# A change to a kernel

A Trainium2 kernel in Tile. Each change is traced through the code before it is run; then its result is given, and at the end why.

## The reference

~~~python
import jax, jax.numpy as jnp
from jax import lax
import numpy as np
D_MODEL = 1024
BATCH = 1
SEQ = 1024
DEPTH = 2
CHUNK = 64
HEAD_DIM = 64
ATT_HEADS = 6
ATT_WIDTH = ATT_HEADS * HEAD_DIM
ATT_LEFT_CHUNKS = 8
ATT_BAND = (ATT_LEFT_CHUNKS + 1) * CHUNK
REL_CLIP = 128
CONV_WIDTH = D_MODEL // 4
CONV_KERNEL = 31
RET_HEADS = 6
RET_WIDTH = RET_HEADS * HEAD_DIM
D_MIX = ATT_WIDTH + CONV_WIDTH + RET_WIDTH
D_IN = 3 * ATT_WIDTH + 2 * CONV_WIDTH + 4 * RET_WIDTH
SPLITS = (ATT_WIDTH, 2 * ATT_WIDTH, 3 * ATT_WIDTH,
          3 * ATT_WIDTH + 2 * CONV_WIDTH,
          3 * ATT_WIDTH + 2 * CONV_WIDTH + RET_WIDTH,
          3 * ATT_WIDTH + 2 * CONV_WIDTH + 2 * RET_WIDTH,
          3 * ATT_WIDTH + 2 * CONV_WIDTH + 3 * RET_WIDTH)
D_FF = 4 * D_MODEL
ROPE_BASE = 10000.0
EPS = 1e-6
NEG_INF = -1e30
kernel_name = "hybrid_chunk_attn_conv_retention_encoder"
def rms_norm(x, g):
    xf = x.astype(jnp.float32)
    y = xf * lax.rsqrt(jnp.mean(xf * xf, axis=-1, keepdims=True) + EPS)
    return (y * g.astype(jnp.float32)).astype(x.dtype)
def layer_norm(x):
    xf = x.astype(jnp.float32)
    mu = jnp.mean(xf, axis=-1, keepdims=True)
    var = jnp.mean(jnp.square(xf - mu), axis=-1, keepdims=True)
    return (xf - mu) * lax.rsqrt(var + EPS)
def chunk_attention(q, k, v, rel_bias):
    b, s, _ = q.shape
    nc = s // CHUNK
    shp = (b, nc, CHUNK, ATT_HEADS, HEAD_DIM)
    q = q.reshape(shp) * (HEAD_DIM ** -0.5)
    k = k.reshape(shp)
    v = v.reshape(shp)
    pad = ((0, 0), (ATT_LEFT_CHUNKS, 0), (0, 0), (0, 0), (0, 0))
    kp, vp = jnp.pad(k, pad), jnp.pad(v, pad)
    band_idx = jnp.arange(nc)[:, None] + jnp.arange(ATT_LEFT_CHUNKS + 1)[None, :]
    kb = kp[:, band_idx].reshape(b, nc, ATT_BAND, ATT_HEADS, HEAD_DIM)
    vb = vp[:, band_idx].reshape(b, nc, ATT_BAND, ATT_HEADS, HEAD_DIM)
    scores = jnp.einsum('bnqhd,bnkhd->bnhqk', q, kb).astype(jnp.float32)
    qpos = jnp.arange(CHUNK)
    kpos = jnp.arange(ATT_BAND)
    rel = qpos[:, None] + ATT_LEFT_CHUNKS * CHUNK - kpos[None, :]
    rel_idx = jnp.clip(rel, -REL_CLIP, REL_CLIP) + REL_CLIP
    bias = rel_bias[:, rel_idx].astype(jnp.float32)
    key_chunk = jnp.arange(nc)[:, None] + (kpos // CHUNK)[None, :] - ATT_LEFT_CHUNKS
    valid = key_chunk >= 0
    scores = jnp.where(valid[None, :, None, None, :], scores + bias[None, None], NEG_INF)
    p = jax.nn.softmax(scores, axis=-1).astype(v.dtype)
    o = jnp.einsum('bnhqk,bnkhd->bnqhd', p, vb)
    return o.reshape(b, s, ATT_WIDTH)
def conv_module(u, conv_w, conv_b, ln_g, ln_b):
    a, gate = jnp.split(u, 2, axis=-1)
    y = a * jax.nn.sigmoid(gate)
    y = jnp.pad(y, ((0, 0), (CONV_KERNEL - 1, 0), (0, 0)))
    y = lax.conv_general_dilated(y, conv_w[:, None, :], (1,), 'VALID',
                                 dimension_numbers=('NWC', 'WIO', 'NWC'),
                                 feature_group_count=CONV_WIDTH) + conv_b
    y = layer_norm(y) * ln_g.astype(jnp.float32) + ln_b.astype(jnp.float32)
    return jax.nn.silu(y).astype(u.dtype)
def rotary(x, pos):
    half = HEAD_DIM // 2
    inv = 1.0 / (ROPE_BASE ** jnp.linspace(0.0, 1.0, half, dtype=jnp.float32))
    ang = pos[:, None] * inv[None, :]
    cos = jnp.cos(ang)[None, :, None, :]
    sin = jnp.sin(ang)[None, :, None, :]
    x1 = x[..., :half].astype(jnp.float32)
    x2 = x[..., half:].astype(jnp.float32)
    out = jnp.concatenate([x1 * cos - x2 * sin, x2 * cos + x1 * sin], axis=-1)
    return out.astype(x.dtype)
def retention(q, k, v, g):
    b, s, _ = q.shape
    nc = s // CHUNK
    dt = q.dtype
    pos = jnp.arange(s, dtype=jnp.float32)
    q = rotary(q.reshape(b, s, RET_HEADS, HEAD_DIM), pos)
    k = rotary(k.reshape(b, s, RET_HEADS, HEAD_DIM), pos) * (HEAD_DIM ** -0.5)
    shp = (b, nc, CHUNK, RET_HEADS, HEAD_DIM)
    qc, kc, vc = q.reshape(shp), k.reshape(shp), v.reshape(shp)
    log_g = jnp.log1p(-(2.0 ** (-5.0 - jnp.arange(RET_HEADS, dtype=jnp.float32))))
    idx = jnp.arange(CHUNK, dtype=jnp.float32)
    diff = idx[:, None] - idx[None, :]
    intra = jnp.where(diff >= 0, jnp.exp(jnp.maximum(diff, 0.0) * log_g[:, None, None]), 0.0)
    xi = jnp.exp((idx + 1.0)[None, :] * log_g[:, None]).astype(dt)
    zeta = jnp.exp((CHUNK - 1.0 - idx)[None, :] * log_g[:, None]).astype(dt)
    gamma_c = jnp.exp(CHUNK * log_g).astype(dt)
    sc = jnp.einsum('bnihd,bnjhd->bnhij', qc, kc) * intra.astype(dt)
    y_intra = jnp.einsum('bnhij,bnjhe->bnihe', sc, vc)
    kv = jnp.einsum('bnjhd,hj,bnjhe->nbhde', kc, zeta, vc)
    def step(state, kv_n):
        return state * gamma_c[None, :, None, None] + kv_n, state
    _, state_prev = lax.scan(step, jnp.zeros_like(kv[0]), kv)
    y_cross = jnp.einsum('bnihd,hi,nbhde->bnihe', qc, xi, state_prev)
    y = (y_intra + y_cross).reshape(b, s, RET_HEADS, HEAD_DIM)
    y = layer_norm(y).reshape(b, s, RET_WIDTH)
    return (jax.nn.silu(g.astype(jnp.float32)) * y).astype(dt)
def hybrid_layer(x, g_mix_pre, g_mix_post, g_mlp_pre, g_mlp_post, w_in, rel_bias,
                 conv_w, conv_b, conv_ln_g, conv_ln_b, w_out, w_up, w_down):
    h = rms_norm(x, g_mix_pre)
    u = h @ w_in
    aq, ak, av, cu, rq, rk, rv, rg = jnp.split(u, SPLITS, axis=-1)
    y_att = chunk_attention(aq, ak, av, rel_bias)
    y_conv = conv_module(cu, conv_w, conv_b, conv_ln_g, conv_ln_b)
    y_ret = retention(rq, rk, rv, rg)
    mix = jnp.concatenate([y_att, y_conv, y_ret], axis=-1) @ w_out
    x = x + rms_norm(mix, g_mix_post)
    h = rms_norm(x, g_mlp_pre)
    f = jnp.square(jax.nn.relu(h @ w_up)) @ w_down
    return x + rms_norm(f, g_mlp_post)
def setup_inputs(seed: int = 0) -> dict:
    key = jax.random.key(seed)
    ks = jax.random.split(key, 16)
    f32 = jnp.float32
    def nrm(k, shape, scale):
        return jax.random.normal(k, shape, f32) * scale
    def gain(k, shape):
        return 1.0 + nrm(k, shape, 0.02)
    return {
        "x": nrm(ks[0], (BATCH, SEQ, D_MODEL), 1.0),
        "norm_mix_pre": gain(ks[1], (DEPTH, D_MODEL)),
        "norm_mix_post": gain(ks[2], (DEPTH, D_MODEL)),
        "norm_mlp_pre": gain(ks[3], (DEPTH, D_MODEL)),
        "norm_mlp_post": gain(ks[4], (DEPTH, D_MODEL)),
        "w_in": nrm(ks[5], (DEPTH, D_MODEL, D_IN), D_MODEL ** -0.5),
        "attn_rel_bias": nrm(ks[6], (DEPTH, ATT_HEADS, 2 * REL_CLIP + 1), 0.5),
        "conv_w": nrm(ks[7], (DEPTH, CONV_KERNEL, CONV_WIDTH), CONV_KERNEL ** -0.5),
        "conv_b": nrm(ks[8], (DEPTH, CONV_WIDTH), 0.02),
        "conv_ln_g": gain(ks[9], (DEPTH, CONV_WIDTH)),
        "conv_ln_b": nrm(ks[10], (DEPTH, CONV_WIDTH), 0.02),
        "w_out": nrm(ks[11], (DEPTH, D_MIX, D_MODEL), D_MIX ** -0.5),
        "w_up": nrm(ks[12], (DEPTH, D_MODEL, D_FF), D_MODEL ** -0.5),
        "w_down": nrm(ks[13], (DEPTH, D_FF, D_MODEL), D_FF ** -0.5),
    }
def reference(x, norm_mix_pre, norm_mix_post, norm_mlp_pre, norm_mlp_post, w_in,
              attn_rel_bias, conv_w, conv_b, conv_ln_g, conv_ln_b, w_out, w_up, w_down):
    for l in range(DEPTH):
        x = hybrid_layer(x, norm_mix_pre[l], norm_mix_post[l], norm_mlp_pre[l], norm_mlp_post[l],
                         w_in[l], attn_rel_bias[l], conv_w[l], conv_b[l], conv_ln_g[l],
                         conv_ln_b[l], w_out[l], w_up[l], w_down[l])
    return x
_drawn_inputs = setup_inputs
def setup_inputs(seed=0):
    import zlib
    import numpy as np
    out = dict(_drawn_inputs(seed))
    spreads = {}
    factors = {'norm_mlp_pre': 8.658,
     'norm_mlp_post': 10.132,
     'conv_ln_g': 10.615,
     'conv_ln_b': 10.976,
     'norm_mix_post': 2.976,
     'attn_rel_bias': 2.929}
    for name, (base, spread) in spreads.items():
        noise = np.random.default_rng([zlib.crc32(name.encode()), seed]).standard_normal(out[name].shape)
        drawn = base * np.exp(spread * noise) if base else spread * noise
        out[name] = __import__('jax').numpy.asarray(drawn.astype(out[name].dtype))
    for name, factor in factors.items():
        out[name] = (out[name] * factor).astype(out[name].dtype)
    return out
~~~

## The kernel

This version passes the check below. Parts that the changes do not touch are left out, as marked.

~~~python
from contextlib import ExitStack
import numpy as np
import concourse.bass as bass
import concourse.tile as tile
from concourse import mybir
from concourse._compat import with_exitstack
F32 = mybir.dt.float32
F32R = mybir.dt.float32r
AF = mybir.ActivationFunctionType
ALU = mybir.AluOpType
PSUM = bass.MemoryType.PSUM
DRAM = bass.MemoryType.DRAM
P = 128
S = 1024
D = 1024
NT = S // P
KT = D // P
# ... lines 18 to 23 left out
LAG = 100
LEFTS = [0, 4, 1, 5, 2, 6, 3, 7]
# ... lines 26 to 49 left out
):
    nc = tc.nc
    const = ctx.enter_context(tc.tile_pool(name="const", bufs=1))
    dram = ctx.enter_context(tc.tile_pool(name="dram", bufs=1, space=DRAM))
# ... lines 54 to 69 stand in the diff
        return banks[i]
    ring = ["d", "s", "r"]
    def dense_bank():
        ring.append(ring.pop(0))
        return bank(ring[-1])
    class Block:
        def __init__(self, pool, name, stays):
            self.pool, self.name, self.stays = pool, name, stays
# ... lines 78 to 83 stand in the diff
        return [b[:, 1024 * i:1024 * i + 1024] for i in range(2)]
    def load_const(src, shape, name):
        t = const.tile(shape, F32, name=name)
        nc.sync.dma_start(out=t, in_=src)
# ... lines 88 to 90 left out
    class Weights:
        def __init__(self, blocks):
            self.raw, self.n = quad(blocks[0].tile()), 0
            self.hi, self.lo = [[quad(b.tile(F32R)) for b in blocks[i:i + 2]] for i in (1, 3)]
        def load(self, src, ncols):
            i = self.n % 8
            self.n += 1
            raw, hi, lo = self.raw[:, i % 4, :], self.hi[i // 4][:, i % 4, :], self.lo[i // 4][:, i % 4, :]
            nc.sync.dma_start(out=raw[:, :ncols], in_=src)
            nc.scalar.copy(hi[:, :ncols], raw[:, :ncols])
            nc.vector.tensor_tensor(
                out=lo[:, :ncols], in0=raw[:, :ncols], in1=hi[:, :ncols].bitcast(F32), op=ALU.subtract
            )
            return hi, lo
# ... lines 105 to 113 left out
    def mm3(ps, a_hi, a_lo, b_hi, b_lo, first, last, more=False):
        nc.tensor.matmul(ps, lhsT=a_hi, rhs=b_hi, start=first, stop=False, skip_group_check=more)
        nc.tensor.matmul(ps, lhsT=a_hi, rhs=b_lo, start=False, stop=False, skip_group_check=more)
        nc.tensor.matmul(ps, lhsT=a_lo, rhs=b_hi, start=False, stop=last, skip_group_check=more)
    class HT:
        def __init__(self, blocks):
            self.h = [[quad(blocks[2 * i + j].tile(F32R)) for j in range(2)] for i in range(2)]
            self.l = [[quad(blocks[4 + 2 * i + j].tile(F32R)) for j in range(2)] for i in range(2)]
        def hi(self, half, k):
            return self.h[half][k // 4][:, k % 4, :]
        def lo(self, half, k):
            return self.l[half][k // 4][:, k % 4, :]
        def put(self, half, j, cs, ps):
            hi, lo = self.h[half][j][:, :, cs], self.l[half][j][:, :, cs]
            nc.scalar.copy(hi, ps)
            nc.vector.tensor_tensor(out=lo, in0=ps, in1=hi.bitcast(F32), op=ALU.subtract)
    class Quarters:
# ... lines 131 to 142 stand in the diff
        if xt is None:
            xt = epool.tile([P, D], F32, name="xt")
        n = D // parts
        for c in range(parts):
            nc.sync.dma_start(out=xt[:, c * n:(c + 1) * n], in_=x_src[t * P:(t + 1) * P, c * n:(c + 1) * n])
        return xt
    def prenorm(t, xt, h, gpre, ht, lag, parts=1):
        n = D // parts
        ss = small.tile([P, parts], F32, name=f"ss{parts}")
        for c in range(parts):
            square_sum(ss[:, c:c + 1], xt[:, c * n:(c + 1) * n], h[:, c * n:(c + 1) * n])
        if parts > 1:
            r = rstd_sum(ss)
        else:
            r = rstd_of(ss, 1, float(D), 1.0, EPS)
        for c in range(parts):
# ... lines 159 to 164 stand in the diff
                ps = bank("ot"[j]).rearrange("p (a b) -> p a b", b=P)
                for i in range(4):
                    k = 4 * j + i
                    nc.tensor.transpose(out=ps[:, i, :], in_=h[:, k * P:(k + 1) * P], identity=ident)
            ht.put(half, j, slice(tl * P, (tl + 1) * P), ps)
    def rstd_sum(ss):
        ms = small.tile([P, 1], F32, name="ms2h")
        nc.vector.tensor_scalar(out=ms, in0=ss[:, 0:1], scalar1=ss[:, 1:2], scalar2=1.0 / D,
# ... lines 173 to 177 left out
    def residual(t, xt, zs, ss, gpost, x_dst, pool=None):
        for c in range(2):
            cs = slice(c * 512, (c + 1) * 512)
# ... lines 181 to 185 left out
        for c in range(2):
            cs = slice(c * 512, (c + 1) * 512)
# ... lines 188 to 190 left out
    def load_gain(pool, src, l, name, g=None):
# ... lines 192 to 195 left out
    class Groups(dict):
        def pop(self, key):
            got = dict.pop(self, key)
            return got if isinstance(got[0], tuple) and len(got[0]) == 2 and not isinstance(got[0][1], int) else load_group(got)
# ... lines 200 to 215 left out
    def sub(eng, out, a, b):
        eng.tensor_tensor(out=out, in0=a, in1=b, op=ALU.subtract)
    def add(eng, out, a, b):
        eng.tensor_tensor(out=out, in0=a, in1=b, op=ALU.add)
    def parts_of(raw, hi, lo):
# ... lines 221 to 343 stand in the diff
        KIND = {1: 0, 2: 1, 3: 2, 4: 3, 5: 4, 6: 5, 7: 6}
        SEQ = [1, 6, 2, 5, 7, 3, 4]
        def load_f(i, g):
            b, raw = take()
            nc.sync.dma_start(out=raw.rearrange("p (g n) -> p g n", g=2),
                              in_=fd[KIND[i], 2 * g:2 * g + 2].rearrange("g p n -> p g n"))
            return b, raw
        def load_w(g, j, n):
            b, raw = take()
# ... lines 353 to 358 left out
        def product(ps, f, w, more):
            for t in range(4):
                o = ps[t // 2][:, 512 * (t % 2):512 * (t % 2) + 512]
                ts = slice(t * P, (t + 1) * P)
                for k in range(4):
                    mm3(o, f[0][:, k, ts], f[1][:, k, ts], w[0][:, k, :], w[1][:, k, :], k == 0 and not more, k == 3, more)
# ... lines 365 to 369 left out
        G, fst, wst = {}, {}, {}
        def prepare(n):
# ... lines 372 to 374 left out
            if i == 1:
                G.update({name: load_w(g, j, k) for name, j, k in (("11", 0, 0), ("12", 0, 1), ("22", 1, 1), ("21", 1, 0))})
                raw = G["11"]
# ... lines 378 to 382 left out
            elif i == 4:
                raw = G["21"]
                sub(V, raw[1], raw[1], G["t2"][1])
                give(G["t2"][0])
            else:
                raw = {2: G["21"], 5: G["11"], 7: G["12"], 3: G["22"]}[i]
            wst[n] = stage(raw[1])
            if i not in (1, 2, 6):
                give(raw[0])
            f = load_f(i, g)
            fst[n] = stage(f[1])
# ... lines 394 to 400 stand in the diff
                sets.reverse()
                first, second = sets
            ps = first if i in (1, 2, 7, 4) else second
            product(ps, fst[n][0], wst[n][0], i in (2, 3, 4))
# ... lines 405 to 413 stand in the diff
                for h in range(2):
                    add(V, halves(acc[name])[h], ps[h], halves(acc[name])[h])
            if g == NG - 1 and i == 6:
# ... lines 417 to 430 stand in the diff
            weights.__init__(wb)
            prep_in(l + 1, 0)
            prep_now(("in", l + 1, 0))
        for t in range(NT):
            cs = slice(512 * (t % 4), 512 * (t % 4) + 512)
            z = [acc[name][:, cs] for name in (("c11", "c12") if t < 4 else ("c21", "c22"))]
            xt, h = bufs[2 * (t % 4)], bufs[2 * (t % 4) + 1]
            ss = small.tile([P, 2], F32, name="sss", bufs=NT)
# ... lines 439 to 445 left out
    ht = HT(kept[0:8])
    with tc.tile_pool(name="epi0", bufs=3, reuse_waits="tile") as epool:
        for t in range(NT):
            parts = 2 if t < 2 else 1
            xt = load_x(t, x_in, epool, parts)
            if t == 0:
                gpre = load_gain(epool, g_mix_pre, 0, "gpre")
                ident = load_const(c_ident, [P, P], "ident")
# ... lines 454 to 459 left out
    sin = load_const(c_sin, [P, NT, 32], "sin")
    dec = load_const(c_dec, [P, 3, NT, 4], "dec")
# ... lines 462 to 464 left out
    nc.gpsimd.memset(far[64:P, 0:64], BIG)
    x_cur = x_in
    hblocks, wblocks = kept[0:8], kept[8:13]
# ... lines 468 to 477 stand in the diff
            z0 = {t: kT[1 + i // 2][:, 512 * (i % 2):512 * (i % 2) + 512] for i, t in enumerate(LEFTS[:4])}
            z0.update({t: vf[:, 512 * i:512 * i + 512] for i, t in enumerate(LEFTS[4:])})
            z1 = U.rearrange("p h c -> p (h c)").rearrange("p (z c) -> p z c", z=3)
            sss = [small.tile([P, 2], F32, name="sss", bufs=NT) for _ in range(NT)]
# ... lines 482 to 488 stand in the diff
                    split[t, kh] = mh, ml
                return split[t, kh]
            def out_steps(wt, c, t, z, mq, alloc, tag=None):
                ps = bank(tag) if tag else dense_bank()
                for kh in range(KT // mq):
                    mh, ml = out_split(t, kh, mq, alloc)
                    if kh + 1 < KT // mq:
                        out_split(t, kh + 1, mq, alloc)
                    split.pop((t, kh))
                    for i in range(mq):
                        k = mq * kh + i
                        yield lambda: mm3(ps, mh[:, i, :], ml[:, i, :], wt[k][0], wt[k][1], k == 0, k == KT - 1)
                nc.scalar.copy(z, ps)
                square_sum(sss[t][:, c:c + 1], ps, ps)
            mixer(tc, l, locals_=dict(
                dram=dram, small=small, ident=ident, cos=cos, sin=sin, dec=dec, tri=tri,
                far=far, rel_bias=rel_bias, conv_w=conv_w, conv_p=conv_p, mm3=mm3, rstd_of=rstd_of,
                bank=bank, dense_bank=dense_bank, groups=groups, prep_in=prep_in, prep_out=prep_out, ht=ht, mix=mix,
                mp=mp, kT=kT, V=V, U=U, out_split=out_split, out_steps=out_steps, z0=z0,
            ))
            with tc.tile_pool(name=f"oe{l}", bufs=2, reuse_waits="tile") as epool:
                gpost = load_gain(mp, g_mix_post, l, "ks0", vf[:, 2048:3072])
                gpre = load_gain(mp, g_mlp_pre, l, "ks0")
                quarters = Quarters(hblocks)
                wt = groups.pop(("out", l, 1))
                turns = ["ks1", "ks2"]
                def right_part():
# ... lines 516 to 534 stand in the diff
def mixer(tc, l, locals_):
    nc = tc.nc
    L = locals_
    dram, small, ident = L["dram"], L["small"], L["ident"]
    cos, sin, dec, tri, far = L["cos"], L["sin"], L["dec"], L["tri"], L["far"]
    mm3, rstd_of, groups, prep_in, prep_out = L["mm3"], L["rstd_of"], L["groups"], L["prep_in"], L["prep_out"]
    ht, mix, bank, dense_bank = L["ht"], L["mix"], L["bank"], L["dense_bank"]
    mp, kT, V, U = L["mp"], L["kT"], L["V"], L["U"]
    with ExitStack() as late:
        cpool = tc.alloc_tile_pool(name=f"cv{l}", bufs=2, reuse_waits="tile")
# ... lines 545 to 559 left out
        cw = mp.tile([P, 2, CK], F32, name="cw")
        nc.sync.dma_start(out=cw, in_=L["conv_w"][l])
        cp = mp.tile([P, 2, 3], F32, name="cp")
        nc.sync.dma_start(out=cp, in_=L["conv_p"][l])
        nc.vector.tensor_scalar_mul(cw, cw, 0.5)
        nc.vector.tensor_scalar_mul(cp[:, :, 1:3], cp[:, :, 1:3], 0.5)
        ypad = [cpool.tile([P, CK - 1 + S], F32, name=f"ypad{b}", bufs=1) for b in range(2)]
# ... lines 567 to 573 stand in the diff
            ps = [dense_bank() for _ in cts]
            for k in range(KT):
                for j, ct in enumerate(cts):
                    mm3(ps[j], wt[k][0][:, ct * P:(ct + 1) * P], wt[k][1][:, ct * P:(ct + 1) * P],
                        ht.hi(half, k), ht.lo(half, k), k == 0, k == KT - 1)
            return ps
        def units_N(wt, n, ts):
            ps = [dense_bank() for _ in ts]
            for k in range(KT):
                for j, t in enumerate(ts):
                    half, tl = divmod(t, 4)
# ... lines 585 to 588 left out
        def split_keys(p, src, cs):
# ... lines 590 to 593 left out
            ops = []
            for hh in range(2):
                hs, os = slice(64 * hh, 64 * hh + 64), slice(64 - 64 * hh, 128 - 64 * hh)
                ops += [
# ... lines 598 to 600 left out
                    lambda hs=hs, os=os, hh=hh: nc.vector.tensor_tensor(
                        out=klo[hs, cs], in0=src[hs, :], in1=twin[hh][hs, cs].bitcast(F32), op=ALU.subtract),
                ]
            return ops
        class Att:
            def __init__(self, p, i):
                self.p, self.i = p, i
                self.j0 = max(0, i - 4)
                self.nk = (i - self.j0 + 1) * P
# ... lines 610 to 616 stand in the diff
                    nc.scalar.copy(self.qs[hs, hh, :], q[hs, :])
                    nc.vector.tensor_tensor(out=self.qs[ls, hh, :], in0=q[hs, :],
                                            in1=self.qs[hs, hh, :].bitcast(F32), op=ALU.subtract)
# ... lines 620 to 651 left out
            def turn(self, hh, c):
                nj = self.nk // P
                b0, b1 = ((0, min(nj, 3)), (3, nj))[c]
                if b0 >= b1:
                    return
                sb = self.sb[hh]
                pps = bank("t")
                for j in range(b0, b1):
                    nc.tensor.transpose(out=pps[:, (j - b0) * P:(j - b0 + 1) * P],
                                        in_=sb[:, j * P:(j + 1) * P], identity=ident)
                (nc.vector.tensor_copy if c == hh else nc.scalar.copy)(
                    sb[:, b0 * P:b1 * P], pps[:, 0:(b1 - b0) * P])
            def values(self, hh):
# ... lines 665 to 667 left out
                if hh == 0:
                    self.o = wk.tile([P, P], F32, name="att_o", bufs=3)
                ops = bank("o")[:, 0:64]
                for j in range(nj):
                    nc.tensor.matmul(ops, lhsT=sb[:, j * P:(j + 1) * P],
                                     rhs=V[:, self.j0 + j, h * 64:(h + 1) * 64], start=j == 0, stop=j == nj - 1)
                nc.vector.tensor_scalar(out=self.o[:, 64 * hh:64 * hh + 64], in0=ops, scalar1=self.rden[hh],
                                        scalar2=None, op0=ALU.mult)
# ... lines 676 to 682 stand in the diff
            def tap(k):
                src = v4(ypad[b][:, half * 512 + k:half * 512 + k + 512])
                if k == 0:
                    nc.vector.tensor_scalar(out=acc, in0=src, scalar1=cw[:, b, 0:1], scalar2=cp[:, b, 0:1],
                                            op0=ALU.mult, op1=ALU.add)
                else:
                    nc.vector.scalar_tensor_tensor(out=acc, in0=src, scalar=cw[:, b, k:k + 1], in1=acc,
                                                   op0=ALU.mult, op1=ALU.add)
            for k in range(CK):
                steps.append(lambda k=k: tap(k))
            return steps
# ... lines 694 to 700 stand in the diff
            nc.vector.bn_aggr(mv, st)
            r = rstd_of(mv[:, 1:2], 1, 1.0, 1.0, EPS)
            buf = wk.tile([P, 640], F32, name="sb", bufs=5)
            n, z = buf[:, 0:256], buf[:, 256:512]
            nc.vector.tensor_scalar(out=n, in0=ps, scalar1=mv[:, 0:1], scalar2=r, op0=ALU.subtract, op1=ALU.mult)
            return t, n, z
        def conv_post2(t, n, z):
            ps2 = bank("o")[:, 0:256]
            for b in range(2):
                nc.tensor.transpose(out=ps2[:, b * P:(b + 1) * P], in_=n[:, b * P:(b + 1) * P], identity=ident)
            th = n
            for b in range(2):
# ... lines 713 to 719 stand in the diff
            nc.gpsimd.memset(state[p], 0.0)
        def ret_a(p, t, ps):
            qk0 = wk.tile([P, 256], F32, name="qk0", bufs=1)
            v = wk.tile([P, P], F32, name="rv", bufs=1)
            th = wk.tile([P, P], F32, name="rth", bufs=2)
            sg = th
# ... lines 726 to 757 left out
        def ret_values(p, t, qk, v, sg, qkT, sc):
# ... lines 759 to 780 left out
            for hh in range(2):
                hs = slice(64 * hh, 64 * hh + 64)
                nc.vector.scalar_tensor_tensor(out=y[:, hs], in0=y[:, hs], scalar=mv[:, hh, 0:1], in1=sg[:, hs],
                                               op0=ALU.subtract, op1=ALU.mult)
            y2 = y.rearrange("p (h d) -> p h d", h=2)
            nc.vector.tensor_tensor(out=y2, in0=y2, in1=r.unsqueeze(2).broadcast_to([P, 2, 64]), op=ALU.mult)
            return p, t, y
# ... lines 788 to 794 stand in the diff
            else:
                prep_out(l, 0)
            return groups.pop(("in", l, g))
        def v_units(wt, ts):
            for t0 in ts:
                for j, ps in enumerate(units_N(wt, 384, (t0, t0 + 1))):
                    nc.scalar.copy(V[:, t0 + j, :], ps[:, :384])
        v_units(nxt(0), (0, 2))
        wt = nxt(1)
        for half in range(2):
            for b in range(2):
                pg, pa = units_T(wt, (2 * b, 2 * b + 1), half)
                th = cpool.tile([P, 512], F32, name="gth")
# ... lines 808 to 825 left out
        wt = nxt(2)
        for half in range(2):
# ... lines 828 to 830 left out
        wt = nxt(3)
        for half in range(2):
# ... lines 833 to 836 left out
        wk = late.enter_context(tc.tile_pool(name=f"wk{l}", bufs=2, reuse_waits="tile"))
        atts = [Att(p, i) for p in range(3) for a in range(4) for i in (a, a + 4)]
        rets = [(p, t) for p in range(3) for t in range(NT)]
        N = len(rets)
        wts, parts, convs = {}, {}, {}
# ... lines 842 to 854 left out
            def step(at, fn, m, lim=N):
                if 0 <= m < lim:
                    c.append((at, lambda: fn(m)))
# ... lines 858 to 909 left out
        with tc.manual_schedule(engines={mybir.EngineType.PE}):
# ... lines 911 to 923 left out
    step = i[:, None] + P * np.arange(NT) + 1.0
# ... lines 925 to 947 left out
def kernel(**inputs):
# ... lines 949 to 959 left out
    for name in _ORDER:
        v = np.ascontiguousarray(a[name])
        arrays[f"in_{name}_dram"] = v
        args.append(nc.dram_tensor(f"in_{name}_dram", v.shape, mybir.dt.from_np(v.dtype), kind="ExternalInput").ap())
    args.append(nc.dram_tensor("out_0_dram", (S, D), F32, kind="ExternalOutput").ap())
# ... lines 965 to 968 left out
~~~

## The check

Each version is built for the chip and then run in the instruction-level simulator with its race detector on. The run must end, and the outputs must be finite and agree with the reference within bounds. A version can fail by a data race, a semaphore race, a deadlock, NaN or inf, wrong values, a read of memory that it has not written, or a refusal by the build. The simulator fills memory that was never written with NaN and refuses most reads of bytes that still belong to an earlier tile. Tile gives a tile its slot at its first write; tiles of one tag take their slots in the order in which the code first writes them, while other ready work may be reordered; a deadlock over slots is found when the kernel is built. The race detector takes semaphore waits and drains, with what follows from them, as order. Queue order serves between TensorE's matmuls and transposes, except in the row-tile case below; on another engine it does not order a compute instruction's write after an earlier compute instruction's read, whatever the distance. It also counts as data races, when nothing orders them, two engines on one PSUM bank and 32-partition quadrant, reads included; two matmuls from different row tiles of one tiling mode into one bank and quadrant; and two Pool instructions in which different Q7 cores both read or both write the same 16 partitions, the cores being counted from each operand's start partition. A wait on an engine's compute instruction covers its earlier compute instructions. Most reads of SBUF or PSUM bytes last written under another tensor's name are refused, padding included.

## Change 1, to the kernel above

~~~diff
--- before.py
+++ after.py
@@ -54,16 +54,26 @@
     small = ctx.enter_context(tc.tile_pool(name="small", bufs=4))
     bpool = ctx.enter_context(tc.tile_pool(name="bpool", bufs=1))
     places = {"d": [0, 1], "s": [2, 3], "r": [4, 5], "o": [6], "t": [7]}
-    pool_now = []
-    banks = []
-    def open_psum(n):
-        if pool_now:
-            pool_now.pop().release()
-        pool = tc.alloc_tile_pool(name="psum", bufs=1, space=PSUM, reuse_waits="tile")
-        pool_now.append(pool)
-        return [pool.tile([P, 4096 // n], F32, name=f"pb{n}_{i}") for i in range(n)]
-    banks.extend(open_psum(8))
-    ctx.callback(lambda: pool_now.pop().release())
+    pools, banks = {}, {}
+    def open_psum(order, n):
+        for i in reversed(order):
+            if i in pools:
+                pools.pop(i).release()
+        got = []
+        for i in order:
+            pools[i] = tc.alloc_tile_pool(name=f"psum{i}", bufs=1, space=PSUM, reuse_waits="tile",
+                                          side="left" if i < 2 else "right")
+            got.append([pools[i].tile([P, 1024 // n], F32, name=f"pb{n}_{i}_{j}") for j in range(n)])
+        return got
+    STACKS = ([0, 1], [3, 2])
+    def as_banks():
+        for order in STACKS:
+            for i, pair in zip(order, open_psum(order, 2)):
+                banks[2 * i], banks[2 * i + 1] = pair
+    def as_pairs(which):
+        return [pair[0] for pair in open_psum(STACKS[which], 1)]
+    as_banks()
+    ctx.callback(lambda: [pools[i].release() for i in (1, 0, 2, 3)])
     def bank(tag):
         i = places[tag][0]
         places[tag].append(places[tag].pop(0))
@@ -78,6 +88,16 @@
         def tile(self, dt=F32):
             return self.pool.tile([P, 2048], dt, name=self.name)
     kept = [Block(bpool, f"kb{i}", True) for i in range(13)]
+    kblock = Block(bpool, "kk", True)
+    class Double:
+        def __init__(self, name):
+            self.name = name
+        def tile(self):
+            return bpool.tile([P, 4096], F32, name=self.name)
+        def two(self):
+            t = self.tile()
+            return t[:, 0:2048], t[:, 2048:4096]
+    doubles = Double("ma"), Double("mb")
     def quad(b):
         return b.rearrange("p (a n) -> p a n", a=4)
     def halves(b):
@@ -131,12 +151,18 @@
         def __init__(self, blocks):
             self.raw = {(j, n): blocks[2 * j + n].tile() for j in range(2) for n in range(2)}
             self.parts = {j: [quad(blocks[4 + 2 * j + i].tile(F32R)) for i in range(2)] for j in range(2)}
+            self.t2 = None
         def put(self, half, j, cs, ps):
-            nc.scalar.copy(quad(self.raw[j, half])[:, :, cs], ps)
+            raw = quad(self.raw[j, half])[:, :, cs]
+            nc.scalar.copy(raw, ps)
             if half == 0:
                 hi, lo = [b[:, :, cs] for b in self.parts[j]]
                 nc.scalar.copy(hi, ps)
                 nc.vector.tensor_tensor(out=lo, in0=ps, in1=hi.bitcast(F32), op=ALU.subtract)
+            else:
+                t1 = quad(self.raw[0, 0])[:, :, cs]
+                out, sub = (t1, t1) if j == 0 else (quad(self.t2)[:, :, cs], t1)
+                nc.vector.tensor_tensor(out=out, in0=raw, in1=sub, op=ALU.subtract)
     def square_sum(ss, t, junk):
         nc.scalar.activation(out=junk, in_=t, func=AF.Square, accum_out=ss)
     def load_x(t, x_src, epool, parts=1, xt=None):
@@ -159,6 +185,10 @@
             cs = slice(c * n, (c + 1) * n)
             nc.vector.scalar_tensor_tensor(out=h[:, cs], in0=xt[:, cs], scalar=r, in1=gpre[:, cs],
                                            op0=ALU.mult, op1=ALU.mult)
+        if lag is None:
+            return
+        turn_tile(t, h, ht, lag)
+    def turn_tile(t, h, ht, lag=0):
         half, tl = divmod(t, 4)
         for j in range(2):
             with tc.high_priority(offset=-lag):
@@ -221,123 +251,161 @@
         nc.scalar.copy(hi, raw)
         nc.vector.tensor_tensor(out=lo, in0=raw, in1=hi.bitcast(F32), op=ALU.subtract)
         return hi, lo
-    def feed_up(l, quarters, hb, wb, fb, fd, pairs):
-        R, V = quarters.raw, nc.vector
-        rows = {1: quarters.parts[0], 2: quarters.parts[1]}
-        def moving_sums():
-            t1, t3, t4, t2 = R[0, 0], R[0, 1], R[1, 0], fb[0].tile()
-            sub(V, t1, R[0, 1], R[0, 0])
-            sub(V, t2, R[1, 1], t1)
-            sub(V, t4, R[1, 0], t2)
-            for i, raw, hi, lo in ((6, t2, fb[1], fb[2]), (7, t3, fb[3], fb[4]), (5, t1, fb[5], fb[6]),
-                                   (4, t4, fb[0], hb[1]), (3, R[1, 1], hb[0], hb[2])):
-                if i == 7:
-                    sub(V, t3, R[1, 1], t3)
-                rows[i] = parts_of(quad(raw), quad(hi.tile(F32R)), quad(lo.tile(F32R)))
-        raws = [fb[11], wb[0], fb[10]]
-        ring = [b.tile(F32R) for b in wb[1:4]]
-        s1, s2 = [quad(h) for h in halves(wb[4].tile())]
-        fbufs = {}
-        def fbuf(name):
-            if not fbufs:
-                names = ["u2", "q11", "u3", "q21", "q12", "f1", "f2", "f4"]
-                tiles = [h for b in (fb[7], fb[8], fb[9], hb[3]) for h in halves(b.tile())]
-                fbufs.update(zip(names, tiles))
-            return fbufs[name]
-        a, b, c, d = pairs
-        def turn(ring):
-            ring.append(ring.pop(0))
-            return ring[-1]
-        def load(q):
-            out = []
+    class FeedUp:
+        def __init__(self, l, quarters, wb, fd):
+            self.l, self.quarters, self.wb, self.fd = l, quarters, wb, fd
+            self.wring = None
+        def split(self, raw, block):
+            hi, lo = [quad(h) for h in halves(block.tile(F32R))]
+            return parts_of(raw, hi, lo)
+        def fetch(self, raw, j, q):
+            r = quad(raw)
+            nc.sync.dma_start(out=r, in_=w_up[self.l, j * 512:(j + 1) * 512, q * 512:(q + 1) * 512]
+                              .rearrange("(a p) c -> p a c", p=P))
+            return r
+        def weights_a(self):
+            self.mixa = doubles[0].two()
+            self.quarters.t2 = self.mixa[0]
+            self.r = [self.fetch(self.mixa[1], 0, 0)]
+            self.w1 = self.split(self.r[0][:, :, 0:256], self.wb[0])
+        def weights_b(self):
+            self.kraw = kblock.tile()
+            self.r.append(self.fetch(self.kraw, 1, 0))
+        def early(self, pairs):
+            wb, self.z, self.y = self.wb, *pairs
+            self.u = [halves(x) for x in doubles[1].two()]
+            first, second = self.quarters.parts[0], self.quarters.parts[1]
+            tmp = quad(wb[1].tile())
             for j in range(2):
-                r = quad(turn(raws).tile())
-                nc.sync.dma_start(out=r, in_=w_up[l, j * 512:(j + 1) * 512, q * 512:(q + 1) * 512]
-                                  .rearrange("(a p) c -> p a c", p=P))
-                out.append(r)
-            return out
-        def quarters_of(r):
-            return [r[j][:, :, 256 * f:256 * f + 256] for j in range(2) for f in range(2)]
-        def weights_of(i, r):
-            a11, a21, a12, a22 = quarters_of(r)
-            hi, lo = [quad(h) for h in halves(turn(ring))]
-            return parts_of({1: a11, 2: a12, 3: a12, 4: a22, 5: s1, 6: s2, 7: a21}[i], hi, lo)
-        def stationary_sums(r):
-            a11, a21, a12, a22 = quarters_of(r)
-            G = nc.gpsimd
-            add(G, s1, a21, a22)
-            sub(G, s2, s1, a11)
-            sub(G, a21, a11, a21)
-        def last_sum(r):
-            a11, a21, a12, a22 = quarters_of(r)
-            sub(nc.gpsimd, a12, a12, s2)
-        def product(ps, w, rhs, more=False):
+                nc.sync.dma_start(out=tmp[:, :, 256 * j:256 * j + 256],
+                                  in_=w_up[self.l, j * 512:(j + 1) * 512, 512:768].rearrange("(a p) c -> p a c", p=P))
+            self.product(self.z, self.w1, first)
+            nc.scalar.copy(self.u[0][0], self.z)
+            v1 = self.split(tmp[:, :, 0:256], wb[2])
+            yield
+            self.product(self.y, v1, first)
+            nc.scalar.copy(self.u[1][0], self.y)
+            w2 = self.split(self.r[1][:, :, 0:256], wb[4])
+            v2 = self.split(tmp[:, :, 256:512], wb[3])
+            yield
+            for i, (ps, w) in enumerate(((self.z, w2), (self.y, v2))):
+                self.product(ps, w, second, True)
+                self.square(self.u[i][1], ps)
+        def product(self, ps, w, rhs, more=False):
             for k in range(4):
                 for f in range(2):
                     fs = slice(f * P, (f + 1) * P)
                     mm3(ps[:, 512 * f:512 * f + 512], w[0][:, k, fs], w[1][:, k, fs], rhs[0][:, k, :], rhs[1][:, k, :],
                         k == 0 and not more, k == 3, more)
-        def square(x):
-            nc.scalar.activation(out=x, in_=x, func=AF.Relu)
+        def square(self, x, src=None):
+            nc.scalar.activation(out=x, in_=x if src is None else src, func=AF.Relu)
             nc.scalar.activation(out=x, in_=x, func=AF.Square)
-        def keep(kind, q, x):
-            nc.sync.dma_start(out=fd[kind, q], in_=x)
-        r = load(0)
-        for q in range(8):
-            if q == 0:
-                product(a, weights_of(1, r), rows[1])
-                product(c, weights_of(2, r), rows[2])
-                stationary_sums(r)
-                moving_sums()
-                u2, q11, u3, q21, q12, f1, f2, f4 = [fbuf(n) for n in ("u2", "q11", "u3", "q21", "q12", "f1", "f2", "f4")]
-                nc.scalar.copy(u2, a)
-                add(V, q11, c, u2)
-                square(q11)
-                product(b, weights_of(6, r), rows[6])
+        def rest(self, hb, fb, pairs):
+            R, V, G, wb = self.quarters.raw, nc.vector, nc.gpsimd, self.wb
+            x, d = pairs[1], pairs[0]
+            a, b, c = self.y, x, self.z
+            rows = {1: self.quarters.parts[0], 2: self.quarters.parts[1]}
+            product, square = self.product, self.square
+            t1, t2, t3, t4, b22 = R[0, 0], self.quarters.t2, R[0, 1], R[1, 0], R[1, 1]
+            def moving_part(i, raw, hi, lo):
+                rows[i] = parts_of(quad(raw), quad(hi.tile(F32R)), quad(lo.tile(F32R)))
+            def moving(i):
+                if i == 7:
+                    sub(V, t3, b22, t3)
+                elif i == 4:
+                    sub(V, t4, t4, t2)
+                moving_part(i, *{6: (t2, fb[0], fb[1]), 7: (t3, fb[2], fb[3]), 5: (t1, fb[5], fb[6]),
+                                 4: (t4, hb[1], hb[3]), 3: (b22, hb[0], wb[1])}[i])
+            ring = [wb[2], wb[0], wb[3]]
+            s1, s2 = [quad(h) for h in halves(fb[4].tile())]
+            raws = [wb[4], self.mixa[1], kblock]
+            def turn(ring):
+                ring.append(ring.pop(0))
+                return ring[-1]
+            def load(q):
+                out = []
+                for j in range(2):
+                    t = turn(raws)
+                    out.append(self.fetch(t.tile() if isinstance(t, Block) else t, j, q))
+                return out
+            def quarters_of(r):
+                return [r[j][:, :, 256 * f:256 * f + 256] for j in range(2) for f in range(2)]
+            def weights_of(i, r):
+                a11, a21, a12, a22 = quarters_of(r)
+                return self.split({1: a11, 2: a12, 3: a12, 4: a22, 5: s1, 6: s2, 7: a21}[i], turn(ring))
+            def stationary_sums(r):
+                a11, a21, a12, a22 = quarters_of(r)
+                add(G, s1, a21, a22)
+                sub(G, s2, s1, a11)
+                sub(G, a21, a11, a21)
+            def last_sum(r):
+                a11, a21, a12, a22 = quarters_of(r)
+                sub(G, a12, a12, s2)
+            def keep(kind, q, x):
+                nc.sync.dma_start(out=self.fd[kind, q], in_=x)
+            r = self.r
+            stationary_sums(r)
+            moving(6)
+            u3, q21 = halves(self.mixa[0])
+            for q in range(8):
+                u2, q11 = self.u[q % 2]
+                if q > 1:
+                    product(a, weights_of(1, r), rows[1])
+                    nc.scalar.copy(u2, a)
+                w = weights_of(6, r)
+                if q == 0:
+                    moving(5)
+                product(b, w, rows[6])
                 add(V, u2, b, u2)
-            else:
-                product(a, weights_of(1, r), rows[1])
-                nc.scalar.copy(u2, a)
-                product(b, weights_of(6, r), rows[6])
-                add(V, u2, b, u2)
-                product(a, weights_of(2, r), rows[2], True)
-                nc.scalar.activation(out=q11, in_=a, func=AF.Relu)
-                nc.scalar.activation(out=q11, in_=q11, func=AF.Square)
-            last_sum(r)
-            keep(0, q, q11)
-            product(c, weights_of(7, r), rows[7])
-            add(V, u3, c, u2)
-            product(d, weights_of(5, r), rows[5])
-            add(V, u3, d, u3)
-            square(u3)
-            keep(3, q, u3)
-            product(c, weights_of(4, r), rows[4], True)
-            add(V, q21, c, u2)
-            square(q21)
-            keep(1, q, q21)
-            product(d, weights_of(3, r), rows[3], True)
-            if q < 7:
-                r = load(q + 1)
-                stationary_sums(r)
-            add(V, q12, d, u2)
-            square(q12)
-            G = nc.gpsimd
-            add(G, f1, q12, u3)
-            keep(4, q, f1)
-            sub(G, f2, f1, q11)
-            keep(5, q, f2)
-            sub(G, q12, q11, q12)
-            keep(6, q, q12)
-            sub(G, f4, q21, f2)
-            keep(2, q, f4)
-        return [raws[0], *hb[4:6], fb[1], fb[2], *hb[6:8], raws[1], fb[3], fb[4], fb[5], fb[6], fb[0], hb[1],
-                raws[2], wb[4], hb[0], hb[2], *wb[1:4], fb[7], fb[8], fb[9], hb[3]]
+                if q > 1:
+                    product(a, weights_of(2, r), rows[2], True)
+                    square(q11, a)
+                last_sum(r)
+                keep(0, q, q11)
+                w = weights_of(5, r)
+                if q == 0:
+                    moving(7)
+                product(d, w, rows[5])
+                add(V, u3, d, u2)
+                w = weights_of(7, r)
+                if q == 0:
+                    moving(3)
+                product(c, w, rows[7])
+                add(V, u3, c, u3)
+                square(u3)
+                keep(3, q, u3)
+                w = weights_of(3, r)
+                if q == 0:
+                    moving(4)
+                    own = halves(hb[2].tile())
+                product(d, w, rows[3], True)
+                q12, f1 = own
+                add(V, q12, d, u2)
+                square(q12)
+                w = weights_of(4, r)
+                product(c, w, rows[4], True)
+                if q < 7:
+                    r = load(q + 1)
+                    stationary_sums(r)
+                add(V, q21, c, u2)
+                square(q21)
+                keep(1, q, q21)
+                add(G, f1, q12, u3)
+                keep(4, q, f1)
+                sub(G, u2, f1, q11)
+                keep(5, q, u2)
+                sub(G, q12, q11, q12)
+                keep(6, q, q12)
+                sub(G, q11, q21, u2)
+                keep(2, q, q11)
+            order = [raws[0], *hb[4:6], fb[0], fb[1], *hb[6:8], fb[4], fb[5], fb[6], raws[1], fb[2], fb[3], ring[0],
+                     hb[0], wb[1], ring[1], hb[1], hb[3], ring[2], raws[2], hb[2]]
+            return [b for b in order if isinstance(b, Block)]
     def feed_down(l, free, fd, x_src, x_dst, last, pairs):
         V = nc.vector
         free = list(free)
-        def take(dt=F32, passing=True):
-            i = 0 if passing else next(i for i, b in enumerate(free) if not b.stays)
-            b = free.pop(i)
+        def take(dt=F32):
+            b = free.pop(0)
             return b, b.tile(dt)
         def give(*blocks):
             free.extend(blocks)
@@ -394,7 +462,7 @@
             give(f[0])
         sets = [pairs[2:4], pairs[0:2]]
         prepare(0)
-        acc = {}
+        acc, begun = {}, set()
         for n, (g, i) in enumerate(steps):
             prepare(n + 1)
             if i == 1:
@@ -405,9 +473,14 @@
             give(*wst.pop(n)[1], *fst.pop(n)[1])
             name = {1: "u", 6: "u", 2: "c11", 5: "c22", 7: "c22", 3: "c12", 4: "c21"}[i]
             if name not in acc:
-                own, acc[name] = take(F32, False)
                 if name == "u":
-                    ublock = own
+                    ublock, acc["u"] = take()
+                elif name == "c11":
+                    acc["c11"], acc["c12"] = doubles[0].two()
+                elif name == "c22":
+                    acc["c21"], acc["c22"] = doubles[1].two()
+            if name not in begun:
+                begun.add(name)
                 for h in range(2):
                     nc.scalar.copy(halves(acc[name])[h], ps[h])
             else:
@@ -417,14 +490,14 @@
                 for name in ("c12", "c21", "c22"):
                     add(V, acc[name], acc[name], acc["u"])
                 give(ublock)
-        banks[:] = open_psum(8)
+        as_banks()
         mine = [b for b in free if not b.stays]
         gains, bufs = mine[0].tile(), [h for b in mine[1:5] for h in halves(b.tile())]
         gpost = load_gain(None, g_mlp_post, l, "gpost", halves(gains)[0])
         ht = hb = wb = None
         if not last:
             gpre = load_gain(None, g_mix_pre, l + 1, "gpre", halves(gains)[1])
-            mykept = [b for b in free if b.stays]
+            mykept = [b for b in free if b.stays and b is not kblock]
             assert len(mykept) == len(kept), (len(mykept), len(free))
             hb, wb = mykept[0:8], mykept[8:13]
             ht = HT(hb)
@@ -468,10 +541,9 @@
     for l in range(DEPTH):
         x_mid = dram.tile([S, D], F32, name=f"x_mid{l}")
         x_nxt = out if l == DEPTH - 1 else dram.tile([S, D], F32, name=f"x_nxt{l}")
-        with tc.tile_pool(name=f"mix{l}", bufs=1, reuse_waits="tile") as mixp, \
-                tc.tile_pool(name=f"mx{l}", bufs=1, reuse_waits="tile") as mp:
-            mix = mixp.tile([P, NT, KT, P], F32, name="mix")
-            kT = [None] + [mp.tile([P, S], F32, name=f"kT{p}") for p in (1, 2)]
+        with tc.tile_pool(name=f"mx{l}", bufs=1, reuse_waits="tile") as mp:
+            mix = [b.tile().rearrange("p (t k b) -> p t k b", t=4, b=P) for b in doubles]
+            kT = [None, *halves(kblock.tile())]
             V = mp.tile([P, NT, 384], F32, name="V")
             U = mp.tile([P, HEADS, 256], F32, name="U")
             vf = V.rearrange("p t c -> p (t c)")
@@ -482,7 +554,7 @@
             split = {}
             def out_split(t, kh, mq, alloc):
                 if (t, kh) not in split:
-                    src = mix[:, t, mq * kh:mq * kh + mq, :]
+                    src = mix[t // 4][:, t % 4, mq * kh:mq * kh + mq, :]
                     mh, ml = alloc()
                     nc.scalar.copy(mh, src)
                     nc.vector.tensor_tensor(out=ml, in0=src, in1=mh.bitcast(F32), op=ALU.subtract)
@@ -516,19 +588,38 @@
                     turns.reverse()
                     t = mp.tile([P, 2, 4, P], F32R, name=turns[0])
                     return t[:, 0], t[:, 1]
-                for t in range(NT):
-                    z = [z0[t], z1[:, t % 3, :]]
-                    for step in out_steps(wt, 1, t, z[1], 4, right_part):
-                        step()
+                fd = dram.tile([7, 8, P, 1024], F32, name=f"fd{l}")
+                up = FeedUp(l, quarters, wblocks, fd)
+                ring[:] = ["s", "r", "d"]
+                normed = {}
+                def finish(t, z):
                     xt = load_x(t, x_cur, epool)
                     residual(t, xt, z, sss[t], gpost, x_mid)
-                    h = epool.tile([P, D], F32, name="h")
-                    prenorm(t, xt, h, gpre, quarters, LAG)
+                    normed[t] = epool.tile([P, D], F32, name="h")
+                    prenorm(t, xt, normed[t], gpre, quarters, None)
+                with tc.manual_schedule(engines={mybir.EngineType.PE}):
+                    for t in range(NT):
+                        z = [z0[t], z1[:, t % 3, :]]
+                        for step in out_steps(wt, 1, t, z[1], 4, right_part):
+                            step()
+                        if t >= 2:
+                            turn_tile(t - 2, normed.pop(t - 2), quarters)
+                        if t == 4:
+                            up.weights_a()
+                        if t == 6:
+                            up.weights_b()
+                        finish(t, z)
+                    early = up.early(as_pairs(0))
+                    for t in (6, 7):
+                        next(early)
+                        turn_tile(t, normed.pop(t), quarters)
+                    for _ in early:
+                        pass
         with tc.tile_pool(name=f"ff{l}", bufs=1, reuse_waits="tile") as fpool:
-            fb = [Block(fpool, f"fb{i}", False) for i in range(12)]
-            fd = dram.tile([7, 8, P, 1024], F32, name=f"fd{l}")
-            pairs = open_psum(4)
-            order = feed_up(l, quarters, hblocks, wblocks, fb, fd, pairs)
+            fb = [Block(fpool, f"fb{i}", False) for i in range(7)]
+            late = as_pairs(1)
+            order = up.rest(hblocks, fb, late)
+            pairs = [up.y, late[1], up.z, late[0]]
             last = l == DEPTH - 1
             hblocks, wblocks, ht = feed_down(l, order, fd, x_mid, x_nxt, last, pairs)
         x_cur = x_nxt
@@ -567,7 +658,7 @@
         for b in range(2):
             nc.gpsimd.memset(ypad[b][:, 0:CK - 1], 0.0)
         def rows(k, half):
-            return mix[:, 4 * half:4 * half + 4, k, :]
+            return mix[half][:, :, k, :]
         def v4(ap):
             return ap.rearrange("p (a b) -> p a b", b=P)
         def units_T(wt, cts, half):
@@ -610,7 +701,7 @@
                 self.sb, self.mn, self.rden = [None, None], [None, None], [None, None]
                 self.o = None
             def queries(self):
-                q = mix[:, self.i, 5 + self.p, :]
+                q = mix[self.i // 4][:, self.i % 4, 5 + self.p, :]
                 self.qs = wk.tile([P, 2, P], F32R, name="qs")
                 for hh in range(2):
                     hs, ls = slice(64 * hh, 64 * hh + 64), slice(64 - 64 * hh, 128 - 64 * hh)
@@ -676,7 +767,7 @@
             def out(self):
                 ops = bank("o")[:, 0:P]
                 nc.tensor.transpose(out=ops, in_=self.o, identity=ident)
-                nc.scalar.copy(mix[:, self.i, 5 + self.p, :], ops)
+                nc.scalar.copy(mix[self.i // 4][:, self.i % 4, 5 + self.p, :], ops)
         def conv_taps(b, half):
             steps = []
             acc = rows(b, half)
@@ -694,7 +785,7 @@
         def conv_post(t):
             ps = bank("o")[:, 0:256]
             for b in range(2):
-                nc.tensor.transpose(out=ps[:, b * P:(b + 1) * P], in_=mix[:, t, b, :], identity=ident)
+                nc.tensor.transpose(out=ps[:, b * P:(b + 1) * P], in_=mix[t // 4][:, t % 4, b, :], identity=ident)
             st = small.tile([P, 6], F32, name="cst")
             mv = small.tile([P, 2], F32, name="cmv")
             nc.vector.bn_stats(st, ps)
@@ -713,7 +804,7 @@
                 nc.scalar.activation(out=z[:, b * P:(b + 1) * P], in_=ps2[:, b * P:(b + 1) * P], func=AF.Identity,
                                      scale=cp[:, b, 1:2], bias=cp[:, b, 2:3])
             nc.scalar.activation(out=th, in_=z, func=AF.Tanh)
-            nc.vector.scalar_tensor_tensor(out=mix[:, t, 0:2, :], in0=v4(th), scalar=1.0, in1=v4(z),
+            nc.vector.scalar_tensor_tensor(out=mix[t // 4][:, t % 4, 0:2, :], in0=v4(th), scalar=1.0, in1=v4(z),
                                            op0=ALU.add, op1=ALU.mult)
         state = [mp.tile([P, P], F32, name=f"state{p}") for p in range(3)]
         for p in range(3):
@@ -788,7 +879,7 @@
         def ret_out(p, t, y):
             ops = bank("r")[:, 0:P]
             nc.tensor.transpose(out=ops, in_=y, identity=ident)
-            nc.scalar.copy(mix[:, t, 2 + p, :], ops)
+            nc.scalar.copy(mix[t // 4][:, t % 4, 2 + p, :], ops)
         def nxt(g):
             if g + 1 < 8:
                 prep_in(l, g + 1)
~~~

### Trace

1. Hunks in order.
- PSUM becomes four pools `psum0..3`. Stack 0 is `[0, 1]` on the left, stack 1 is `[3, 2]` on the right. `as_banks` makes two one-bank tiles per pool, `as_pairs` one two-bank tile per pool.
- New `bpool` tags: `kk` ([P,2048]), `ma` and `mb` ([P,4096]), all with bufs=1.
- `Quarters.put` adds, for half 1, `t1 = raw - t1` (j=0) and `t2 = raw - t1` (j=1).
- `prenorm` with `lag=None` stops before the transposes, which move to `turn_tile`.
- `feed_up` becomes `FeedUp`: `weights_a`, `weights_b`, `early`, `rest`.
- `feed_down`: `take` pops the front, the accumulators other than `u` move to `doubles`, `mykept` excludes `kblock`.
- `mix` becomes tiles of `ma` and `mb`, and `kT` the halves of `kk`.
- The out loop goes under a PE manual schedule, turns lag by two tiles, `early` runs at the end, `fb` has 7 blocks.
- Remaining hunks re-index `mix[t // 4][:, t % 4]`.

2. PSUM. Banks 0-1 are pool 0 ("d"), 2-3 pool 1 ("s"), 4-5 pool 2 ("r"), 6-7 pool 3 ("o", "t"). `as_pairs(0)` releases pools 1 and 0, so "d" and "s" go. After it only `turn_tile` calls `bank`, with "o" and "t" in pool 3, still open. `as_pairs(1)` releases 2 then 3 after the last turn. In `rest`: `a` = pool 1, `c` = pool 0, `b` = pool 2, `d` = pool 3, four distinct tiles. The final release order (1, 0, 2, 3) is last-in first-out on each side.

3. Can the lag deadlock on tag `h` (bufs=2)? Trip t writes `turn_tile(t - 2)` before `finish(t)`. h2 needs the slot of h0, whose transposes stand earlier in trip 2. h6 and h7 hold both slots until the final turns, and nothing asks for a third. The count fits.

4. New tile of `ma`. `weights_a` at t=4 calls `doubles[0].two()`. `mix[0]` holds token tiles 0-3, and its last reader is `out_split` for t=3, earlier in code. The first write is the fetch into `mixa[1]`, which waits only on readers placed before it. `quarters.t2` is first used at `turn_tile(4)`, trip 6, after it is set.

5. `wb[0]` at t=4. Is it free? `Weights` takes `blocks[0]` as raw, 1-2 as hi, 3-4 as lo. `wt` for ("out", l, 1) is popped before the loop and lives in hi/lo. The raw tile's readers are the splits in `load`, traced by then. The old tile ends and `w1` takes the slot. `wb[1]`, `wb[2]`, `wb[4]`, `wb[3]` are retiled only in `early`, after the out matmuls of t=7 in PE order. No cycle forms.

6. `kk` at t=6. `z0` maps LEFTS[:4] = 0, 4, 1, 5 into `kT`. The last read is `finish(5)`, before `weights_b` in trip 6. `mb` is retiled in `early`, after `out_split` for t=7. Its first write is `copy(self.u[0][0], self.z)`.

7. `put` arithmetic. Token tile 4+tl uses the same `cs` as tile tl. At j=0, `t1` = R[0,1] − R[0,0] in place. R[0,0] was written by the turn of tile tl, and its parts were split from `ps`. At j=1, t2 = R[1,1] − t1. Both match the old `moving_sums`. Both inputs are SBUF from partition 0. In `rest`, t4 = R[1,0] − t2 and t3 = b22 − t3 also match.

8. `early`. `parts[0]` and `parts[1]` depend on tiles 0-3 only, turned by trip 5. For q=0, P1 uses `r[0][:, :, 0:256]` (a11) and P2 uses `r[1][:, :, 0:256]` (a12). For q=1, `tmp` holds columns 512:768 of row block j in half j, so `v1` = a11 and `v2` = a12. `z` is copied to `u[0][0]`, then accumulated with `more=True`. Between these, only transposes into banks 6 and 7 run, so the written-bits of `z` and `y` stay set. The Trainium skill, "PSUM — Partial Sum Buffer", states that `first_mm` clears one whole bank, and each f half is its own bank. `u[i][1]` = square(relu(P1+P2)).

9. Retiling in `rest`, q=0. The ring yields wb[2] (old `v1`), wb[0] (`w1`), wb[3] (`v2`), all consumed in `early`. Five splits at q=0 each replace a block whose product stands earlier.
- `moving(6)` reads t2 into fb0/fb1. `moving(5)` reads hb[0] (t1). `moving(7)` reads hb[1] and hb[3].
- `moving(3)` writes hb[0] (t1 already read) and wb[1] (`tmp` already read), and reads b22 = hb[3].
- `moving(4)` writes hb[1] and hb[3], both read before, and reads hb[2].
- `own = halves(hb[2].tile())` follows `moving(4)`, and its first write `add(V, q12, d, u2)` comes after the split of t4.

10. The new alias. `u3, q21 = halves(self.mixa[0])`, and `weights_a` set `self.quarters.t2 = self.mixa[0]`. So `u3` is columns 0:1024 of t2 and `q21` is columns 1024:2048. Is t2 dead when `u3` is first written? Program order at q=0:
- `moving(6)` reads t2.
- `add(V, u3, d, u2)` overwrites t2[:, 0:1024].
- `add(V, u3, c, u3)` and `square(u3)` overwrite it again.
- `moving(4)` then runs `sub(V, t4, t4, t2)`.

All are views of one tile, so the dependency tracking places the subtraction after `square(u3)`. t4[:, 0:1024], k-blocks 0 and 1 of `quad`, becomes R[1,0] minus squared activations of q=0. Columns 1024:2048 are still t2, since `q21` is written later. In the old code `sub(V, t4, R[1, 0], t2)` ran before anything reused t2. No line here saves t2.

11. Reach of the fault. `rows[4]` is split once from this t4 and serves all eight q. `product(c, w, rows[4], True)` feeds `q21`, kept as kinds 1 and 2 in `fd`. Half the contraction of P4 is wrong, for a quarter of the hidden activations. The bytes are written, finite and under the same tile name, so no stale-read refusal or NaN arises. The squared values stay far inside fp32 range, and `norm_mlp_post` scales the normalized error by about 10.

12. Raw ring. `load(1)` takes wb[4] (old `w2`) and `mixa[1]`. The latter holds r[0] of q=0, whose readers precede the load in code, and the same tile gives write-after-read tracking. `load(2)` takes `kblock` and wb[4], `load(3)` `mixa[1]` and `kblock`. Each target's splits stand earlier. The other sums hold: u3 = U2+P5+P7, q12 = U2+P5+P3, and c = P7+P4 as before.

13. `order`. After 14 turns `raws` = [kblock, wb4, mixa[1]], and the AP is filtered out. The list holds eight hb, seven fb, five wb and kblock: 21 blocks. `mykept` has 13, so the assertion holds if all are given back. `mine` needs 5 of 7. Parts of `feed_down` are left out, so peak demand on `free` cannot be counted.

14. Space, in 8 KiB blocks. Mixer: before, 13 kept + 4 mix + 1 kT; now 13 + 1 + 4, equal. Feed-forward: before 13 + 12 = 25; now 18 + 7 = 25. No growth.

15. Weighing. No printed line gives a build refusal, slot cycle or race: the retilings in steps 3-6 and 9 close in program order. The overwrite of t2 before `moving(4)` is certain on every schedule and gives finite wrong values. The forecast is a run that ends with outputs outside the bounds.

Verdict before the run: it gives wrong values (chance of passing: 3 in 100).

### Result

The version gave wrong values.

~~~text
output 0 (1, 1024, 1024): relative error 8.710e-01 (under 2e-2 is asked for); farthest at (0, 492, 635): 37.29413986206055 for -54.377586364746094
~~~

## Trying a fix

Step 10 found this fault: `u3` aliases `t2` and is written before `moving(4)` subtracts `t2`. The relative error of 8.710e-01 against the asked 2e-2, with 37.29 for -54.38 at (0, 492, 635), is the finite damage of step 11. The subtraction has to precede `add(V, u3, d, u2)`.

~~~diff
--- before.py
+++ after.py
@@ -313,5 +313,5 @@
                 if i == 7:
                     sub(V, t3, b22, t3)
-                elif i == 4:
+                elif i == 5:
                     sub(V, t4, t4, t2)
                 moving_part(i, *{6: (t2, fb[0], fb[1]), 7: (t3, fb[2], fb[3]), 5: (t1, fb[5], fb[6]),
~~~

`moving(5)` stands before every write of `u3` and `q21`, so `t4` takes the whole intact `t2`. `t4` is updated in place in `hb[2]`, which nothing reuses before `moving(4)` splits it, and `rows[4]` is still built there. No tile or byte is added. The failing version already built and ran to its outputs, so slot counts should hold. The remaining risk is a second value fault in lines left out. Chance of passing: 92 in 100.

The patched version passed the check.

The pass confirms that an intact `t2` at the subtraction restores the values; the patched version was not run on a chip. The patch cures the fault and adds no wait beyond what the data need. It keeps the alias and the whole change, and gives up only the subtraction's late place: it now stands before `add(V, u2, b, u2)` at q=0. Beside `moving(6)` would also serve.

## Why change 1 failed

The rule comes from the code: `u3`, `q21` and `t2` are views of one tile, so a read takes what the writes before it in program order left. The last read of `t2` therefore has to stand before the first write through the new views. In the kernel before the change `t2` was `fb[0].tile()`, apart from `u3`, and `moving_sums` subtracted it before `fb[0]` was retiled. A chip would execute the same order and compute the same wrong sums (not run).

The trace in hindsight. Step 10 decided it, by the right cause. One clause of step 8 is false: besides the transposes, `self.product(self.y, v1, first)` also runs between the first product into `z` and its accumulation. It writes the banks of pool 1, not those of `z` in pool 0. Likewise the accumulating product of `w2` into `z` runs between the two products into `y`, and writes pool 0 only. So the step's conclusion on the written-bits stands. Step 13 left the peak demand on `free` uncounted because parts of `feed_down` are left out; the run ended with values, so the 21 blocks suffice and the assertion on `mykept` holds. Step 5 rested on the left-out lines behind `groups.pop` for the splits of the raw tile being traced already, and step 6 on the left-out lines of `residual` for the last read of `kT`. The patched version keeps those lines and passes, so the check finds no fault there.

To carry over. When a change gives a scratch buffer the same tile as a live intermediate, as `halves(self.mixa[0])` does with `t2`, list every read of the intermediate in program order and confirm that the last one stands before the first write through the new view to the bytes that it reads. This matters most where the same change also defers those reads into the loop.
